# A change to a kernel

A Trainium2 kernel in raw Bass. Each change is traced through the code before it is run; then its result is given, and at the end why.

## The inputs

From the reference program:

~~~python
D_MODEL = 1024
BATCH = 1
SEQ = 256
DEPTH = 2
N_META = 16
EPS = 1e-6
SSD_D_INNER = 2 * D_MODEL
SSD_HEAD_DIM = 64
SSD_HEADS = SSD_D_INNER // SSD_HEAD_DIM
SSD_GROUPS = 8
SSD_HPG = SSD_HEADS // SSD_GROUPS
SSD_STATE = 128
SSD_CONV = 4
SSD_CHUNK = 128
SSD_CONV_DIM = SSD_D_INNER + 2 * SSD_GROUPS * SSD_STATE
SSD_IN_DIM = SSD_D_INNER + SSD_CONV_DIM + SSD_HEADS
MLA_HEADS = 16
MLA_NOPE = 64
MLA_ROPE = 32
MLA_V = 64
MLA_QK = MLA_NOPE + MLA_ROPE
MLA_Q_RANK = 384
MLA_KV_RANK = 256
MLA_IN_DIM = MLA_Q_RANK + MLA_KV_RANK + MLA_ROPE
ROPE_THETA = 10000.0
ATTN_BLOCK = 128
D_FF = 4 * D_MODEL
N_SSD_LAYERS = (DEPTH + 1) // 2
N_MLA_LAYERS = DEPTH // 2
N_MEM = 256
RMS_EPS = 1e-6
N_SUBNORMS = 6
ML_HEADS = 4
ML_QK_DIM = D_MODEL // 2 // ML_HEADS
ML_V_DIM = D_MODEL // ML_HEADS
ML_CHUNK = 64
ML_GATE_CAP = 15.0
ML_IN_WIDTH = 2 * ML_HEADS * ML_QK_DIM + 2 * D_MODEL + 2 * ML_HEADS
SB_HEADS = 16
SB_HEAD_DIM = D_MODEL // SB_HEADS
SB_BLOCK = 128
XA_HEADS = 4
def setup_inputs(seed=0):
    out = dict(first_inputs(seed))
    for name, value in second_inputs(seed + 1).items():
        if name != "x":
            out[name + "_2"] = value
    return out
def setup_inputs(seed=0):
    import zlib
    import numpy as np
    out = dict(_drawn_inputs(seed))
    spreads = {}
    factors = {'ssd_norm': 2.672,
     'mla_q_a_norm': 8.0,
     'mla_kv_a_norm': 8.0,
     'mla_q_norm': 8.0,
     'mla_k_norm': 8.0,
     'mem_norm_gain_2': 28.159,
     'ml_head_gain_2': 51.136,
     'norm_gains_2': 4.818}
    for name, (base, spread) in spreads.items():
        noise = np.random.default_rng([zlib.crc32(name.encode()), seed]).standard_normal(out[name].shape)
        drawn = base * np.exp(spread * noise) if base else spread * noise
        out[name] = __import__('jax').numpy.asarray(drawn.astype(out[name].dtype))
    for name, factor in factors.items():
        out[name] = (out[name] * factor).astype(out[name].dtype)
    return out
~~~

## The kernel

This version passes the check below. Parts that the changes do not touch are left out, as marked.

~~~python
from contextlib import ExitStack
import concourse.bass as bass
from concourse import mybir
ALU = mybir.AluOpType
ACT = mybir.ActivationFunctionType
AX = mybir.AxisListType
F32 = mybir.dt.float32
F32R = mybir.dt.float32r
T1 = 272
T2 = 256
NMETA = 16
TILES = [(0, 16), (16, 128), (144, 128)]
LATENT = (3, 4, 5, 0, 1, 2)
QUART = [(0, 6), (6, 6), (12, 5), (17, 5)]
# ... lines 15 to 17 left out
_at = 0
for _n, _w in [("eps", 1), ("one", 1), ("lnmix", 16), ("ones", 128), ("ident", 128), ("tri", 128), ("convw", 128),
# ... lines 20 to 26 stand in the diff
    _at += _w
NCOL = _at
NFIRST = COLS["ntge"][0]
KC = {
# ... lines 31 to 37 left out
NWS = 4
LEAD = 3
LEAD_LO = 2
def make_plan():
# ... lines 42 to 44 left out
    def mlp(l):
        up = [[(f"up{l}", 0, 8 * q + j) for j in range(8)] for q in range(4)]
        down = [[(f"down{l}", q, m) for m in range(8)] for q in range(4)]
# ... lines 48 to 55 stand in the diff
    def out(name, fill):
        return [(name, 0, m) for m in range(8)] + fill
# ... lines 58 to 69 left out
PLAN = make_plan()
AT = {b: i for i, b in enumerate(PLAN)}
# ... lines 72 to 89 left out
    def then_inc(self, sem, n):
        return self
class Queue:
    def __init__(self, eng):
        self.eng, self.seen, self.i, self.fed, self.tab, self.root = eng, {}, 0, 0, "", None
    def wait_ge(self, sem, n):
        if self.eng is None:
            return
        assert n >= 1, sem.name
        if self.seen.get(sem.name, 0) < n:
            self.seen[sem.name] = n
            self.eng.wait_ge(sem, n)
    def block(self, name, r, m):
        i = self.i
        assert PLAN[i] == (name, r, m), (PLAN[i], name, r, m)
        self.i += 1
        return i
    def matmul(self, o, l, r, start, stop, skip=False):
        return self.eng.matmul(o, l, r, start=start, stop=stop, skip_group_check=skip) if self.eng else Nothing()
    def transpose(self, o, i, ident):
        return self.eng.transpose(o, i, ident) if self.eng else Nothing()
    def activation(self, o, i, f, scale=1.0, bias=0.0, accum=None):
        if self.eng is None:
            return Nothing()
        if accum is None:
            return self.eng.activation(o, i, f, bias=bias, scale=scale)
        return self.eng.activation(o, i, f, bias=bias, scale=scale, accum_out=accum)
# ... lines 117 to 121 left out
    def tt(self, o, a, b, op):
        return self.eng.tensor_tensor(o, a, b, op) if self.eng else Nothing()
    def ts(self, o, a, s1, op0, s2=None, op1=None):
        if self.eng is None:
            return Nothing()
        if op1 is None:
            return self.eng.tensor_scalar(o, a, s1, None, op0)
        return self.eng.tensor_scalar(o, a, s1, s2, op0, op1)
    def stt(self, o, a, s, b, op0, op1):
        if self.eng is None:
            return Nothing()
        return self.eng.scalar_tensor_tensor(out=o, in0=a, scalar=s, in1=b, op0=op0, op1=op1)
    def copy(self, o, a):
        return self.eng.tensor_copy(o, a) if self.eng else Nothing()
    def recip(self, o, a):
        return self.eng.reciprocal(o, a) if self.eng else Nothing()
    def red(self, o, a, op, negate):
        return self.eng.tensor_reduce(o, a, AX.X, op, negate=negate) if self.eng else Nothing()
    def scan(self, o, a, b, v, op0, op1):
        return self.eng.tensor_tensor_scan(o, a, b, v, op0, op1) if self.eng else Nothing()
    def mset(self, o, v):
        return self.eng.memset(o, v) if self.eng else Nothing()
    def dma(self, o, i):
        return self.eng.dma_start(o, i) if self.eng else Nothing()
def bc(ap, n):
    return ap.unsqueeze(1).broadcast_to([ap.shape[0], n, ap.shape[1]])
def bl(ap, n):
    return ap.unsqueeze(2).broadcast_to([ap.shape[0], ap.shape[1], n])
def build_program(nc, cpack, xin, memin, W, out):
    with ExitStack() as ctx:
        def sb(name, shape, dt=F32):
            return ctx.enter_context(nc.sbuf_tensor(name, shape, dt))
        def sem(name):
            return ctx.enter_context(nc.semaphore(name))
        sigs = []
        def sig(name):
            sigs.append(Sig(sem(name)))
            return sigs[-1]
        cp = sb("cp", [128, NCOL])
        def cc(name, i=0, w=None, p0=0, p1=128):
            a, full = COLS[name]
            return cp[p0:p1, a + i:a + i + (full - i if w is None else w)]
# ... lines 164 to 166 left out
        ASH = sb("ASH", [128, 16, T1], F32R)
        ASL = sb("ASL", [128, 16, T1], F32R)
        RAW = sb("RAW", [128, NRAW, 1024])
        WH = sb("WH", [128, NWS, 1024], F32R)
        WL = sb("WL", [128, NWS, 1024], F32R)
        SCR = sb("SCR", [128, 16128])
        Rbuf = sb("Rbuf", [128, 6, T1])
        SQ = sb("SQ", [128, 8, T1])
        TMP = sb("TMP", [128, 8, T1])
        MX2 = sb("MX2", [128, 16])
        RM = sb("RM", [128, T2])
        banks = [ctx.enter_context(nc.psum_tensor(f"pb{i}", [128, 512], F32)) for i in range(8)]
        SUMS = banks[7]
        RST, RPO, RR2, RKV, RG0, RG1 = range(6)
        def row(n, T):
            return Rbuf[:, n, 0:T]
        at = [0]
# ... lines 184 to 200 left out
        hi, lo = sig("w_high"), sig("w_low")
        use = sig("block_done")
        evd, eva = sig("evicted_dve"), sig("evicted_act")
        high, hn = sig("hn_high"), sig("hn_low")
        square, pair, summed = sig("square"), sig("pair_added"), sig("squares_summed")
        lnr, rough, nw, rms = sig("ln_of_sum"), sig("rms_rough"), sig("newton_step"), sig("rms_done")
        ah, al = sig("as_high"), sig("as_low")
# ... lines 208 to 217 left out
        def dve_split(q, i):
            while q.fed < min(i + LEAD_LO + 1, len(PLAN)):
                j = q.fed
                q.fed += 1
                n = KC[PLAN[j][0]] * 128
                q.wait_ge(*hi[j])
                q.tt(WL[:, j % NWS, 0:n], RAW[:, j % NRAW, 0:n], WH[:, j % NWS, 0:n].bitcast(F32),
                     ALU.subtract).then_inc(*lo(j))
        def load(q, j):
            name, r, m = PLAN[j]
            if j >= NRAW:
                q.wait_ge(*lo[j - NRAW])
            q.dma(RAW[:, j % NRAW, 0:KC[name] * 128], W[name][r, m]).then_inc(s_raw[j % NRAW], 16)
        def bank_of(i):
            name, r, m = PLAN[i]
            return banks[m // 2 % 2 if name == "wqb" else i % 3]
# ... lines 234 to 241 stand in the diff
            elif i >= 3:
                q.wait_ge(*(eva if PLAN[i - 3][0] in ("up0", "up1", "wk") else evd)[i - 3])
        def pe_block(q, name, r, m, T, xs):
# ... lines 245 to 253 stand in the diff
                q.wait_ge(*ready)
                q.matmul(o, wh, xh, k == 0, False)
                q.matmul(o, wh, xl, False, False)
# ... lines 257 to 259 left out
        def act_block(q, name, r, m, T):
            i = q.block(name, r, m)
            act_split(q, i)
            return i, bank_of(i)[:, 0:T]
        def dve_block(q, name, r, m, T):
            i = q.block(name, r, m)
            dve_split(q, i)
            return i, bank_of(i)[:, 0:T]
        def hn_chunks(key):
            T = NORMS[key][3]
            return [(HNH[:, c, 0:T], HNL[:, c, 0:T], hn[key, c]) for c in range(8)]
        def as_chunks(tag, c0, n, T, by=1):
            return [(ASH[:, c0 + c, 0:T], ASL[:, c0 + c, 0:T], al[tag, c // by]) for c in range(n)]
# ... lines 273 to 303 left out
        def act_table(q, key, r, T, D, free=None):
# ... lines 305 to 335 left out
        def act_part(q, tag, c, dst, src, free, *ready, scale=1.0):
            for w in ready:
                q.wait_ge(*w)
            if free:
                q.wait_ge(*free)
            q.activation(dst, src, ACT.Copy, scale).then_inc(*ah(tag, c))
        def dve_part(q, tag, c, dst, src, h):
            q.wait_ge(*ah[tag, c])
            q.tt(dst, src, h.bitcast(F32), ALU.subtract).then_inc(*al(tag, c))
# ... lines 345 to 364 left out
        ident, tap, tanh, silu = sig("conv_base"), sig("conv_tap"), sig("tanh"), sig("silu")
# ... lines 366 to 892 left out
        at[0] = 0
        ql = carve(5, T1)
        kpr = carve(2, T1)
        Kt = carve(16, T1)
        vtk = carve(2, 1024)
        vmt = carve(8, 128)
        Qt = carve(2, 512)
# ... lines 900 to 912 stand in the diff
        IDR = sb("IDR", [128, 128], F32R)
        CMR = sb("CMR", [128, 128], F32R)
        QSQ = SQ[:, 0:4, :].rearrange("p a b -> p (a b)")[:, 0:1024].rearrange("p (a b) -> p a b", b=512)
        SC = 96 ** -0.5
        maskr = sig("mask_rounded")
# ... lines 918 to 937 stand in the diff
        def pe_kv_roots(q):
            q.wait_ge(*rms["mla"])
            for c in range(2):
                q.wait_ge(*square["kv", c])
                t = q.matmul(SUMS[:, 0:T1], cc("ones"), SQ[:, 3 + c, 0:T1], c == 0, c == 1)
            t.then_inc(*summed("kv"))
# ... lines 944 to 950 left out
        def pe_q_roots(q):
            q.wait_ge(*rms["col", "kv"])
            for n in range(2):
                for j in range(3):
                    q.wait_ge(*square["q", j])
                    t = q.matmul(banks[5][:, n:n + 1], SQ[:, 5 + j, QTILES[n]:QTILES[n] + 128], cc("i384"), j == 0, j == 2)
# ... lines 957 to 963 stand in the diff
        def pe_values(q):
            i0, i1 = q.block("wv", 0, 0), q.block("wv", 0, 1)
            for k in range(2):
                q.wait_ge(*al["meta", k])
                q.wait_ge(*lo[(i0, i1)[k]])
            for v in range(6):
# ... lines 970 to 973 left out
                for k, i in enumerate((i0, i1)):
# ... lines 975 to 979 left out
                    wh, wl = WH[:, i % NWS, 512 * f:512 * f + 512], WL[:, i % NWS, 512 * f:512 * f + 512]
# ... lines 981 to 985 left out
                if v < 5:
# ... lines 987 to 1030 stand in the diff
                q.wait_ge(*kw[h])
                if p:
                    q.wait_ge(*ex[h - 2])
                else:
                    q.wait_ge(*vev[5])
                for n, (c0, w) in enumerate(SEGS):
                    o = 256 * e + 128 * n
                    qry = Qt[:, p % 2, o:o + 128]
                    if e:
                        q.matmul(b[:, c0:c0 + w], qry, Kt[:, h, 0:w], n == 0, False, True)
# ... lines 1041 to 1064 stand in the diff
            for n in range(2):
                c = p_columns(1, n, -32)
                t = q.transpose(banks[6][0:32, 256 + 128 * n:384 + 128 * n], P[:, c:c + 32], cc("ident"))
            t.then_inc(*tp2(p))
        def pe_outputs(q, p):
            o = banks[7]
            if p:
                q.wait_ge(*al["o", p - 1])
            else:
# ... lines 1074 to 1096 stand in the diff
                pe_block(q, "mlain", 0, j, T1, xs)
                if n == 0:
                    pe_rest(q, "mla", T1)
                if n == 3:
                    pe_kv_roots(q)
# ... lines 1102 to 1132 stand in the diff
                     scale=cc("qan", j, 1) if j < 3 else cc("kvan", j - 3, 1))
            if j > 2:
# ... lines 1135 to 1140 left out
            q.activation(SQ[:, s, 0:T1], ql[:, j, :], ACT.Square).then_inc(*square(key, c))
        def act_columns(q, key, c0, n):
            q.wait_ge(*rcs[key])
# ... lines 1144 to 1153 stand in the diff
                    act_table(q, "mla", row(RST, T1), T1, 1024, r2[0])
                if j < 5:
                    act_lat(q, j)
                else:
                    q.wait_ge(*evd[AT["mlain", 0, 5]])
                    q.activation(kpr[64:96, 1, :], kpr[64:96, 0, :], ACT.Square).then_inc(*ksq(0))
                if n == 3:
                    act_table(q, "kv", row(RKV, T1), T1, 256)
# ... lines 1162 to 1219 stand in the diff
                act_norm(q, "mlp1", m, evd[i], use[AT["mlain", 0, 2]])
        def dve_low_lat(q, j):
            q.wait_ge(*ah["lat", j])
            q.stt(ASL[:, j, 0:T1], ql[:, j, :], cc("qan", j, 1) if j < 3 else cc("kvan", j - 3, 1),
                  ASH[:, j, 0:T1].bitcast(F32), ALU.mult, ALU.subtract).then_inc(*al("lat", j))
            if j > 2:
                q.wait_ge(*ah["meta", j - 3])
                q.stt(LML[:, j - 3, :].rearrange("p (a b) -> p a b", b=16),
# ... lines 1228 to 1245 stand in the diff
            n, f = divmod(v, 2)
            b = banks[VBANK[v]]
            q.wait_ge(*(vps[v] if v < 5 else use[AT["wv", 0, 1]]))
            q.wait_ge(*rms["col", "kv"])
            if n == 0:
                q.stt(vmt[0:32, 4 * f:4 * f + 4, :], b[0:32, :].rearrange("p (a b) -> p a b", b=128), RC[0:32, 2:3],
# ... lines 1252 to 1257 stand in the diff
            for n, j in enumerate(LATENT):
                i, b = dve_block(q, "mlain", 0, j, T1)
                if n == 0:
                    dve_newton(q, "mla", R, SUMS[:, 0:T1], 1024, rough["mla"])
                    q.wait_ge(*rms["mla"])
# ... lines 1263 to 1266 left out
                else:
                    q.tt(kpr[64:128, 0, :], b[64:128, :], R[64:128, :], ALU.mult).then_inc(*evd(i))
# ... lines 1269 to 1365 stand in the diff
                q.wait_ge(*xadd[0, 3, m])
                q.tt(X[:, m, NMETA:T1], X[:, m, NMETA:T1], b, ALU.add).then_inc(*evd(i))
# ... lines 1368 to 1375 stand in the diff
        Y = carve(8, T2)
# ... lines 1377 to 1523 left out
        at[0] = base
# ... lines 1525 to 1813 left out
        at[0] = base
# ... lines 1815 to 2060 left out
        at[0] = base
# ... lines 2062 to 2281 left out
        block = ctx.enter_context(nc.Block())
# ... lines 2283 to 2297 left out
def kernel(**inputs):
# ... lines 2299 to 2306 left out
    def padded(w, m, at=0):
# ... lines 2308 to 2357 left out
    def put(name, a, i=0, p0=0):
        c = COLS[name][0] + i
        C[p0:p0 + a.shape[0], c:c + a.shape[1]] = a
# ... lines 2361 to 2372 left out
    one = np.ones((128, 128), np.float32)
# ... lines 2374 to 2378 left out
    sel = np.zeros((128, 30), np.float32)
    sel[0:64, 14] = 1.0
    sel[64:128, 15] = 1.0
    put("sel2", sel)
    bdm = np.zeros((128, 128), np.float32)
# ... lines 2384 to 2389 stand in the diff
    ang = (np.arange(T1, dtype=np.float32)[:, None] * inv[None, :]).astype(np.float32)
    put("cs", np.concatenate([np.ones((64, T1), np.float32), np.cos(ang).T, np.cos(ang).T, -np.sin(ang).T,
# ... lines 2392 to 2432 left out
~~~

## The check

Each version is built for the chip and then run in the instruction-level simulator with its race detector on. The run must end, and the outputs must be finite and agree with the reference within bounds. A version can fail by a data race, a semaphore race, a deadlock, NaN or inf, wrong values, a read of memory that it has not written, or a refusal by the build. The simulator fills memory that was never written with NaN and refuses most reads of bytes that still belong to an earlier tile.

## Change 1, to the kernel above

~~~diff
--- before.py
+++ after.py
@@ -20,7 +20,7 @@
                ("convb", 32), ("dtb", 1), ("alog", 1), ("ssdd", 16), ("ssdn", 16), ("lnmlp", 16),
                ("ntge", 128), ("nones", 128),
                ("m384", 384), ("s384", 384), ("n384", 384), ("cmask", 128), ("sel2", 30), ("bdm", 128),
-               ("i384", 1), ("i256", 1), ("cs", 272), ("onerow", 256),
+               ("i384", 1), ("i256", 1), ("rsel", 16), ("cs", 272), ("onerow", 256),
                ("qan", 3), ("kvan", 2), ("qn", 1), ("kn", 1), ("kn1", 1), ("memn", 8), ("ng", 96), ("gatb", 1),
                ("hg", 8)]:
     COLS[_n] = (_at, _w)
@@ -48,8 +48,8 @@
         return up[0] + up[1] + down[0] + up[2] + down[1] + up[3] + down[2] + down[3]
     p += mlp(0)
     p += [("mlain", 0, j) for j in LATENT]
-    p += [("wk", 0, c) for c in range(8)] + [("wv", 0, k) for k in range(2)]
-    p += [("wqb", 0, h) for h in range(16)]
+    p += [("wk", 0, c) for c in range(8)] + [("wqb", 0, h) for h in range(2)] + [("wv", 0, k) for k in range(2)]
+    p += [("wqb", 0, h) for h in range(2, 16)]
     p += [("mlao", 0, m) for m in range(8)]
     p += mlp(1)
     xkv = [[(f"xkv{l}", 0, m) for m in range(16)] for l in range(2)]
@@ -234,8 +234,11 @@
         def pe_bank_free(q, i):
             name, r, m = PLAN[i]
             if name == "wqb":
-                if m % 2 == 0:
-                    q.wait_ge(*(qsq[m // 2 - 2] if m > 3 else eva[AT["wk", 0, 7]]))
+                if m > 3:
+                    if m % 2 == 0:
+                        q.wait_ge(*qsq[m // 2 - 2])
+                else:
+                    q.wait_ge(*eva[AT["wk", 0, 7]])
             elif name == "mlao" and m < 3:
                 q.wait_ge(*qsq[7])
                 q.wait_ge(*kw[15])
@@ -245,9 +248,11 @@
             i = q.block(name, r, m)
             pe_bank_free(q, i)
             q.wait_ge(*lo[i])
+            pe_chunks(q, i, T, xs, 0, KC[name])
+        def pe_chunks(q, i, T, xs, k0, k1):
             o = bank_of(i)[:, 0:T]
-            kc = KC[name]
-            for k in range(kc):
+            kc = KC[PLAN[i][0]]
+            for k in range(k0, k1):
                 xh, xl, ready = xs[k]
                 wh = WH[:, i % NWS, k * 128:(k + 1) * 128]
                 wl = WL[:, i % NWS, k * 128:(k + 1) * 128]
@@ -900,13 +905,12 @@
         RC = carve(8)
         RK = carve(2, T1)
         PP = carve(2, 832)
-        PT1 = carve(512)
-        PT2 = carve(512)
-        OTk = carve(256)
+        PT1 = carve(2, 512)
+        PT2 = carve(2, 512)
         MX = carve(2, 16)
         RH = carve(2, 12)
-        RKH = sb("RKH", [16, T1], F32R)
-        RKL = sb("RKL", [16, T1], F32R)
+        RKP = sb("RKP", [48, T1], F32R)
+        RSEL = sb("RSEL", [48, 16], F32R)
         LMH = sb("LMH", [128, 2, 32], F32R)
         LML = sb("LML", [128, 2, 32], F32R)
         SQM = sb("SQM", [128, 2, 128])
@@ -918,20 +922,19 @@
         rc, rcs = sig("latent_rms"), sig("latent_sums")
         kpe, kfill = sig("k_rope"), sig("k_rope_filled")
         ksq = sig("k_rope_squared")
-        kev, ksp = sig("k_evicted"), sig("k_summed")
-        rkd, rka = sig("k_root_dve"), sig("k_root_act")
+        ksp = sig("k_summed")
+        rkz, rkd, rka = sig("k_root_cleared"), sig("k_root_dve"), sig("k_root_act")
         vps, vev = sig("v_ps"), sig("v_evicted")
         qd, qsq = sig("q_roped"), sig("q_squared")
         csum, qss, lnq, rq, rh = sig("q_sums"), sig("q_ss"), sig("q_ln"), sig("q_rough"), sig("q_root")
         bk, kw = sig("k_root_ps"), sig("k_weighed")
         score, mxd, mbd, ex = sig("scores"), sig("row_max"), sig("max_scaled"), sig("p_exp")
-        tp1, tp2, pt1, pt2 = sig("p_tps"), sig("p_tps_rest"), sig("p_copied"), sig("p_copied_rest")
-        pv, rsd, on, ot = sig("pv_ps"), sig("sum_recip"), sig("o_normed"), sig("o_transposed")
+        rsd, nrm = sig("sum_recip"), sig("p_normed")
+        tp1, tp2, pt1, pt2, ptm = sig("p_tps"), sig("p_tps_rest"), sig("p_copied"), sig("p_copied_rest"), sig("p_copied_meta")
+        pv = sig("pv_ps")
         QTILES = (16, 144)
-        SEGS = ((0, 144), (144, 272))
+        SEGS = ((272, 144), (0, 272))
         VBANK = (3, 4, 6, 3, 4, 6)
-        def pairs(t):
-            return [p if 0 <= p < 8 else None for p in (t, t - 1, t - 2, t - 3)]
         def p_columns(e, n, k0):
             w = SEGS[n][1]
             return 288 * n + w * e + 16 * e + k0
@@ -957,7 +960,7 @@
             t.then_inc(*rcs("q"))
         def pe_ksum(q, c):
             if c == 0:
-                q.wait_ge(*rms["kv"])
+                q.wait_ge(*kpe["inverse"])
             q.wait_ge(*eva[AT["wk", 0, c]])
             t = q.matmul(SUMS[0:16, 0:T1], cc("sel2", 14 - 2 * c, 16), SQ[:, c % 3, 0:T1], c == 0, c == 7)
             t.then_inc(*ksp(c))
@@ -987,44 +990,44 @@
                     t.then_inc(*vps(v))
                 else:
                     t.then_inc(*use(i1))
-        def pe_queries(q, p):
-            for e in range(2):
-                name, r, m = "wqb", 0, 2 * p + e
-                i = q.block(name, r, m)
-                pe_bank_free(q, i)
-                q.wait_ge(*lo[i])
-                o = bank_of(i)[:, 256 * e:256 * e + 256]
-                for k in range(3):
-                    wh = WH[:, i % NWS, k * 128:(k + 1) * 128]
-                    wl = WL[:, i % NWS, k * 128:(k + 1) * 128]
-                    q.wait_ge(*al["lat", k])
-                    q.matmul(o, wh, ASH[:, k, NMETA:T1], k == 0, False)
-                    q.matmul(o, wh, ASL[:, k, NMETA:T1], False, False)
-                    t = q.matmul(o, wl, ASH[:, k, NMETA:T1], False, k == 2)
-                t.then_inc(*use(i))
+                if v == 3:
+                    pe_key_root(q, 0)
+        def pe_query(q, h):
+            i = q.block("wqb", 0, h)
+            pe_bank_free(q, i)
+            q.wait_ge(*lo[i])
+            o = bank_of(i)[:, h % 2 * 256:h % 2 * 256 + 256]
+            for k in range(3):
+                wh = WH[:, i % NWS, k * 128:(k + 1) * 128]
+                wl = WL[:, i % NWS, k * 128:(k + 1) * 128]
+                q.wait_ge(*al["lat", k])
+                q.matmul(o, wh, ASH[:, k, NMETA:T1], k == 0, False)
+                q.matmul(o, wh, ASL[:, k, NMETA:T1], False, False)
+                t = q.matmul(o, wl, ASH[:, k, NMETA:T1], False, k == 2)
+            t.then_inc(*use(i))
         def pe_query_sums(q, p):
             q.wait_ge(*qsq[p])
             if p:
-                q.wait_ge(*kw[2 * p - 1])
+                q.wait_ge(*ex[2 * p - 2])
             else:
-                q.wait_ge(*eva[AT["wk", 0, 7]])
+                q.wait_ge(*vev[3])
             for e in range(2):
                 for n in range(2):
                     c = 2 * e + n
-                    t = q.matmul(banks[2][:, 300 + c:301 + c],
+                    t = q.matmul(banks[3][:, 500 + c:501 + c],
                                  QSQ[0:96, p % 2, 256 * e + 128 * n:256 * e + 128 * n + 128], cc("ones", 0, 1, 0, 96),
                                  True, True)
             t.then_inc(*csum(p))
         def pe_key_root(q, h):
-            if h % 2 == 0:
-                q.wait_ge(*qss[h // 2])
+            if h:
+                q.wait_ge(*kw[h - 1])
             else:
-                q.wait_ge(*kw[h - 1])
-            q.wait_ge(*rkd["low"])
-            sel = IDR[0:16, h:h + 1].broadcast_to([16, 128])
-            q.matmul(banks[2][:, 0:T1], sel, RKH[0:16, :], True, False)
-            q.matmul(banks[2][:, 0:T1], sel, RKL[0:16, :], False, True).then_inc(*bk(h))
+                q.wait_ge(*eva[AT["wk", 0, 7]])
+                q.wait_ge(*rkd["low"])
+            q.matmul(banks[2][:, 0:T1], RSEL[:, h:h + 1].broadcast_to([48, 128]), RKP[:, :], True, True).then_inc(*bk(h))
         def pe_scores(q, p):
+            q.wait_ge(*qd[p])
+            q.wait_ge(*qss[p])
             for e in range(2):
                 h = 2 * p + e
                 b = banks[3 + e]
@@ -1041,24 +1044,26 @@
                     else:
                         q.matmul(b[:, c0:c0 + w - 16], qry, Kt[:, h, 16:w], n == 0, False, True)
                         q.matmul(b[:, c0 + w - 16:c0 + w], qry, Kt[:, h, 0:16], False, False, True)
-                for n, (c0, w) in enumerate(SEGS):
-                    c1 = c0 + w - 16 * (1 - e)
-                    t = q.matmul(b[:, c1 - 128:c1], IDR[:, :], CMR[:, :], False, True, True)
-                t.then_inc(*score(h))
+                c1 = 128 + 16 * e
+                d = b[:, c1:c1 + 288].rearrange("p (a k) -> p a k", a=2)[:, :, 0:128]
+                q.matmul(d, IDR[:, :], bc(CMR[:, :], 2), False, True, True).then_inc(*score(h))
         def pe_transposed(q, p):
             P = PP[:, p % 2, :]
+            q.wait_ge(*nrm[p])
             if p:
                 q.wait_ge(*pt1[p - 1])
             else:
                 q.wait_ge(*rkd["ss"])
             for e in range(2):
-                q.wait_ge(*ex[2 * p + e])
-                for n, (c0, w) in enumerate(SEGS):
+                for n in range(2):
                     c = p_columns(e, n, 0)
                     t = q.transpose(banks[5][:, 256 * e + 128 * n:256 * e + 128 * n + 128], P[:, c:c + 128], cc("ident"))
             t.then_inc(*tp1(p))
+        def pe_transposed_rest(q, p):
+            P = PP[:, p % 2, :]
             if p:
                 q.wait_ge(*pt2[p - 1])
+                q.wait_ge(*ptm[p - 1])
             for e in range(2):
                 c = p_columns(e, 1, 128)
                 q.transpose(banks[6][:, 128 * e:128 * e + 128], P[:, c:c + 128], cc("ident"))
@@ -1074,23 +1079,18 @@
                 q.wait_ge(*rkd["sums"])
             q.wait_ge(*pt1[p])
             q.wait_ge(*pt2[p])
+            q.wait_ge(*ptm[p])
             q.wait_ge(*vev[5])
-            for n in range(2):
-                q.matmul(o[:, 128 * n:128 * n + 128], PT2[0:32, 256 + 128 * n:384 + 128 * n], vmt[0:32, p, :], True, False,
-                         True)
-                for e in range(2):
-                    vc = 128 * p + 64 * e
-                    ov = o[:, 128 * n + 64 * e:128 * n + 64 * e + 64]
-                    t = q.matmul(ov, PT1[:, 256 * e + 128 * n:256 * e + 128 * n + 128], vtk[:, 0, vc:vc + 64], False, n == 0,
-                                 True)
-                    if n:
-                        t = q.matmul(ov, PT2[:, 128 * e:128 * e + 128], vtk[:, 1, vc:vc + 64], False, True, True)
+            q.matmul(o[:, 0:256], vmt[0:32, p, :], PT2[0:32, p % 2, 256:512], True, False, True)
+            for e in range(2):
+                vc = 128 * p + 64 * e
+                q.matmul(o[64 * e:64 * e + 64, 0:256], vtk[:, 0, vc:vc + 64], PT1[:, p % 2, 256 * e:256 * e + 256], False,
+                         False, True)
+            for e in range(2):
+                vc = 128 * p + 64 * e
+                t = q.matmul(o[64 * e:64 * e + 64, 128:256], vtk[:, 1, vc:vc + 64], PT2[:, p % 2, 128 * e:128 * e + 128],
+                             False, True, True)
             t.then_inc(*pv(p))
-        def pe_out_transposed(q, p):
-            q.wait_ge(*on[p])
-            for n in range(2):
-                t = q.transpose(banks[7][:, 256 + 128 * n:384 + 128 * n], OTk[:, 128 * n:128 * n + 128], cc("ident"))
-            t.then_inc(*ot(p))
         def pe_mla(q):
             xs = hn_chunks("mla")
             for n, j in enumerate(LATENT):
@@ -1102,31 +1102,57 @@
             lx = as_chunks("lat", 0, 5, T1)
             for c in range(8):
                 pe_block(q, "wk", 0, c, T1, lx[3:5])
-                if c == 0:
+                if c == 4:
                     pe_q_roots(q)
-                else:
+                if c:
                     pe_ksum(q, c - 1)
+            pe_query(q, 0)
             pe_ksum(q, 7)
+            pe_query(q, 1)
             pe_values(q)
-            for t in range(11):
-                new, sc, pr, out = pairs(t)
-                if new is not None:
-                    pe_queries(q, new)
-                if out is not None:
-                    pe_out_transposed(q, out)
-                if pr is not None:
-                    pe_transposed(q, pr)
-                if sc is not None:
-                    pe_scores(q, sc)
-                if new is not None:
-                    pe_query_sums(q, new)
-                    pe_key_root(q, 2 * new)
-                if pr is not None:
-                    pe_outputs(q, pr)
-                if new is not None:
-                    pe_key_root(q, 2 * new + 1)
-            for m in range(8):
-                pe_block(q, "mlao", 0, m, T2, as_chunks("o", 8, 8, T2))
+            pe_query_sums(q, 0)
+            pe_key_root(q, 1)
+            for t in range(8):
+                pe_scores(q, t)
+                if t < 7:
+                    pe_query(q, 2 * t + 2)
+                if t:
+                    pe_transposed(q, t - 1)
+                if t < 7:
+                    pe_query(q, 2 * t + 3)
+                if t:
+                    pe_transposed_rest(q, t - 1)
+                if t < 7:
+                    pe_key_root(q, 2 * t + 2)
+                if t > 1:
+                    pe_outputs(q, t - 2)
+                if t < 7:
+                    pe_query_sums(q, t + 1)
+                    pe_key_root(q, 2 * t + 3)
+            ox = as_chunks("o", 8, 8, T2)
+            first = []
+            for m in range(3):
+                first.append(q.block("mlao", 0, m))
+            def part(m, k0, k1):
+                if k0 == 0:
+                    pe_bank_free(q, first[m])
+                    q.wait_ge(*lo[first[m]])
+                pe_chunks(q, first[m], T2, ox, k0, k1)
+            part(0, 0, 5)
+            pe_outputs(q, 6)
+            part(1, 0, 5)
+            part(0, 5, 6)
+            pe_transposed(q, 7)
+            pe_transposed_rest(q, 7)
+            part(1, 5, 6)
+            part(2, 0, 6)
+            pe_outputs(q, 7)
+            for m in range(3):
+                part(m, 6, 7)
+            for m in range(3):
+                part(m, 7, 8)
+            for m in range(3, 8):
+                pe_block(q, "mlao", 0, m, T2, ox)
                 pe_feed(q, "mlp1", m, T2, al["o", 7])
         def act_lat(q, j):
             act_part(q, "lat", j, ASH[:, j, 0:T1], ql[:, j, :], use[AT["down0", 2, 7]], evd[AT["mlain", 0, j]],
@@ -1144,10 +1170,41 @@
             q.activation(RC[:, c0:c0 + n], banks[5][:, c0:c0 + n], ACT.Ln, 1.0, cc("eps")).then_inc(*lnr("col", key))
             q.wait_ge(*lnr["col", key])
             q.activation(RC[:, c0:c0 + n], RC[:, c0:c0 + n], ACT.Exp, -0.5).then_inc(*rough("col", key))
+        def act_query_squares(q, p):
+            q.wait_ge(*qd[p])
+            if p > 1:
+                q.wait_ge(*csum[p - 2])
+            elif p == 0:
+                q.wait_ge(*ksp[7])
+            q.activation(QSQ[0:96, p % 2, :], banks[p % 2][0:96, :], ACT.Square).then_inc(*qsq(p))
+        def act_exp(q, p, e):
+            P, M, r = PP[:, p % 2, :], MX[:, p % 2, :], RH[:, p % 2, :]
+            q.wait_ge(*mbd[p, e])
+            if p > 1:
+                q.wait_ge(*tp2[p - 2])
+            for n, (c0, w) in enumerate(SEGS):
+                c = 2 * e + n
+                o = 288 * n + w * e
+                a = q.activation(P[:, o:o + w], banks[3 + e][:, c0:c0 + w], ACT.Exp, r[:, 8 + c:9 + c], M[:, 4 + c:5 + c],
+                                 M[:, 8 + c:9 + c])
+            a.then_inc(*ex(2 * p + e))
+        def act_transposed(q, p):
+            q.wait_ge(*tp1[p])
+            if p > 1:
+                q.wait_ge(*pv[p - 2])
+            q.activation(PT1[:, p % 2, :], banks[5][:, :], ACT.Copy).then_inc(*pt1(p))
+        def act_transposed_meta(q, p):
+            q.wait_ge(*tp2[p])
+            if p > 1:
+                q.wait_ge(*pv[p - 2])
+            q.activation(PT2[0:32, p % 2, 256:512], banks[6][0:32, 256:512], ACT.Copy).then_inc(*ptm(p))
+        def act_out(q, p):
+            act_part(q, "o", p, ASH[:, 8 + p, 0:T2], banks[7][:, 0:256], use[AT["down0", 3, 7]], pv[p])
         def act_mla(q):
             q.table(LOGS)
             q.activation(IDR[:, :], cc("ident"), ACT.Copy).then_inc(*maskr("ident"))
             q.activation(CMR[:, :], cc("cmask"), ACT.Copy).then_inc(*maskr("mask"))
+            q.activation(RSEL[:, :], cc("rsel", 0, 16, 0, 48), ACT.Copy).then_inc(*maskr("selectors"))
             for n, j in enumerate(LATENT):
                 act_block(q, "mlain", 0, j, T1)
                 if n == 0:
@@ -1162,58 +1219,50 @@
                     act_columns(q, "kv", 2, 3)
             for c in range(8):
                 i, b = act_block(q, "wk", 0, c, T1)
-                if c == 0:
+                if c == 5:
                     act_columns(q, "q", 0, 2)
-                q.wait_ge(*kev[2 * c + 1])
+                q.wait_ge(*evd[i])
+                q.activation(Kt[0:64, 2 * c + 1, :], b[64:128, :], ACT.Copy)
                 if c > 2:
                     q.wait_ge(*ksp[c - 3])
                 q.activation(SQ[:, c % 3, 0:T1], b, ACT.Square).then_inc(*eva(i))
+            for e in range(2):
+                act_block(q, "wqb", 0, e, T2)
             act_block(q, "wv", 0, 0, 512)
             q.wait_ge(*rkd["ss"])
             q.activation(RK[0:16, 0, :], RK[0:16, 1, :], ACT.Ln, 1.0 / 96, cc("eps", 0, 1, 0, 16)).then_inc(*lnr("rk"))
             q.wait_ge(*lnr["rk"])
             q.activation(RK[0:16, 0, :], RK[0:16, 0, :], ACT.Exp, -0.5).then_inc(*rough("rk"))
-            q.wait_ge(*rms["rk"])
-            q.activation(RKH[0:16, :], RK[0:16, 0, :], ACT.Copy).then_inc(*rka("high"))
+            act_query_squares(q, 0)
+            q.wait_ge(*rkd["times_kv"])
+            q.wait_ge(*rkz[0])
+            q.activation(RKP[0:16, :], RK[0:16, 1, :], ACT.Copy).then_inc(*rka("high"))
             act_block(q, "wv", 0, 1, 512)
-            for t in range(11):
-                new, sc, pr, out = pairs(t)
-                if new is not None:
-                    for e in range(2):
-                        act_block(q, "wqb", 0, 2 * new + e, T2)
-                if out is not None:
-                    act_part(q, "o", out, ASH[:, 8 + out, 0:T2], banks[7][:, 256:512], use[AT["down0", 3, 7]], ot[out])
-                if new is not None:
-                    q.wait_ge(*qd[new])
-                    if new > 1:
-                        q.wait_ge(*csum[new - 2])
-                    q.activation(QSQ[0:96, new % 2, :], banks[new % 2][0:96, :], ACT.Square).then_inc(*qsq(new))
-                if pr is not None:
-                    q.wait_ge(*tp1[pr])
-                    if pr:
-                        q.wait_ge(*pv[pr - 1])
-                    q.activation(PT1[:, :], banks[5][:, :], ACT.Copy).then_inc(*pt1(pr))
-                    q.wait_ge(*tp2[pr])
-                    q.activation(PT2[:, 0:256], banks[6][:, 0:256], ACT.Copy)
-                    q.activation(PT2[0:32, 256:512], banks[6][0:32, 256:512], ACT.Copy).then_inc(*pt2(pr))
-                if sc is not None:
-                    P, M, r = PP[:, sc % 2, :], MX[:, sc % 2, :], RH[:, sc % 2, :]
-                    q.wait_ge(*mbd[sc])
-                    if sc > 1:
-                        q.wait_ge(*tp2[sc - 2])
-                    for e in range(2):
-                        for n, (c0, w) in enumerate(SEGS):
-                            c = 2 * e + n
-                            o = 288 * n + w * e
-                            a = q.activation(P[:, o:o + w], banks[3 + e][:, c0:c0 + w], ACT.Exp, r[:, 8 + c:9 + c],
-                                             M[:, 4 + c:5 + c], M[:, 8 + c:9 + c])
-                        a.then_inc(*ex(2 * sc + e))
-                if new is not None:
-                    r = RH[:, new % 2, :]
-                    q.wait_ge(*qss[new])
-                    q.activation(r[:, 4:8], r[:, 0:4], ACT.Ln, 1.0 / 96, cc("eps")).then_inc(*lnq(new))
-                    q.wait_ge(*lnq[new])
-                    q.activation(r[:, 4:8], r[:, 4:8], ACT.Exp, -0.5).then_inc(*rq(new))
+            for t in range(8):
+                r = RH[:, t % 2, :]
+                q.wait_ge(*qss[t])
+                q.activation(r[:, 4:8], r[:, 0:4], ACT.Ln, 1.0 / 96, cc("eps")).then_inc(*lnq(t))
+                q.wait_ge(*lnq[t])
+                q.activation(r[:, 4:8], r[:, 4:8], ACT.Exp, -0.5).then_inc(*rq(t))
+                if t > 2:
+                    act_out(q, t - 3)
+                if t < 7:
+                    act_block(q, "wqb", 0, 2 * t + 2, T2)
+                act_exp(q, t, 0)
+                if t:
+                    act_transposed(q, t - 1)
+                if t < 7:
+                    act_query_squares(q, t + 1)
+                act_exp(q, t, 1)
+                if t:
+                    act_transposed_meta(q, t - 1)
+                if t < 7:
+                    act_block(q, "wqb", 0, 2 * t + 3, T2)
+            act_out(q, 5)
+            act_out(q, 6)
+            act_transposed(q, 7)
+            act_transposed_meta(q, 7)
+            act_out(q, 7)
             q.table(LOGS)
             for m in range(8):
                 i, b = act_block(q, "mlao", 0, m, T2)
@@ -1228,18 +1277,28 @@
                       ql[:, j, 0:16].unsqueeze(1).broadcast_to([128, 2, 16]), cc("kvan", j - 3, 1),
                       LMH[:, j - 3, :].bitcast(F32).rearrange("p (a b) -> p a b", b=16), ALU.mult,
                       ALU.subtract).then_inc(*al("meta", j - 3))
-        def dve_rope_keys(q):
+        def dve_rope_keys(q, k):
             v = TMP[64:96, 0, 0:T1]
-            q.wait_ge(*ksq[0])
-            q.ts(kpr[64:128, 0, :], kpr[64:128, 0, :], cc("kn", 0, 1, 64, 128), ALU.mult).then_inc(*kpe("gain"))
-            q.wait_ge(*kpe["gain"])
-            q.tt(v, kpr[96:128, 0, :], cc("cs", 0, T1, 96, 128), ALU.mult).then_inc(*kpe("sin"))
-            q.tt(kpr[64:96, 0, :], kpr[64:96, 0, :], cc("cs", 0, T1, 64, 96), ALU.mult).then_inc(*kpe("cos"))
-            q.wait_ge(*kpe["cos"])
-            q.wait_ge(*rcs["kv"])
-            q.tt(kpr[64:96, 1, :], kpr[64:96, 0, :], v, ALU.add).then_inc(*kpe("turned"))
-            q.wait_ge(*kpe["turned"])
-            q.copy(kpr[96:128, 1, :], kpr[64:96, 1, :]).then_inc(*kpe("twice"))
+            w = TMP[64:128, 1, 0:T1]
+            if k == 0:
+                q.wait_ge(*rms["kv"])
+                q.stt(w, SUMS[64:128, 0:T1], 256 * 1e-6, row(RKV, T1)[64:128, :], ALU.add, ALU.mult).then_inc(*kpe("inverse"))
+                q.wait_ge(*ksq[0])
+                q.ts(kpr[64:128, 0, :], kpr[64:128, 0, :], cc("kn", 0, 1, 64, 128), ALU.mult).then_inc(*kpe("gain"))
+            elif k == 1:
+                q.wait_ge(*kpe["gain"])
+                q.tt(v, kpr[96:128, 0, :], cc("cs", 0, T1, 96, 128), ALU.mult).then_inc(*kpe("sin"))
+                q.tt(kpr[64:96, 0, :], kpr[64:96, 0, :], cc("cs", 0, T1, 64, 96), ALU.mult).then_inc(*kpe("cos"))
+            elif k == 2:
+                q.wait_ge(*kpe["cos"])
+                q.wait_ge(*rcs["kv"])
+                q.tt(kpr[64:96, 1, :], kpr[64:96, 0, :], v, ALU.add).then_inc(*kpe("turned"))
+                q.wait_ge(*kpe["turned"])
+                q.copy(kpr[96:128, 1, :], kpr[64:96, 1, :]).then_inc(*kpe("twice"))
+            elif k == 3:
+                q.wait_ge(*kpe["twice"])
+                q.wait_ge(*kpe["inverse"])
+                q.stt(kpr[64:128, 1, :], kpr[64:128, 1, :], 1.0 / 256, w, ALU.mult, ALU.mult).then_inc(*kpe("scaled"))
         def dve_columns(q, key, c0, n):
             dve_newton(q, ("col", key), RC[:, c0:c0 + n], banks[5][:, c0:c0 + n], 1, rough["col", key])
         def dve_value(q, v):
@@ -1252,6 +1311,53 @@
                       bc(cc("bdm", 0, 128, 0, 32), 4), ALU.mult, ALU.mult).then_inc(*vev(v))
             else:
                 q.ts(vtk[:, n - 1, 512 * f:512 * f + 512], b[:, :], RC[:, 2 + n:3 + n], ALU.mult).then_inc(*vev(v))
+        def dve_query(q, p):
+            q.wait_ge(*use[AT["wqb", 0, 2 * p + 1]])
+            if p > 1:
+                q.wait_ge(*score[2 * p - 3])
+            q.stt(Qt[:, p % 2, :].rearrange("p (e t) -> p e t", e=2),
+                  banks[p % 2][:, :].rearrange("p (e t) -> p e t", e=2), cc("qn"), bc(cc("cs", NMETA, T2), 2),
+                  ALU.mult, ALU.mult).then_inc(*qd(p))
+        def dve_weigh_key(q, h):
+            q.wait_ge(*kfill[h // 2])
+            q.wait_ge(*bk[h])
+            q.stt(Kt[:, h, :], Kt[:, h, :], cc("kn1"), banks[2][:, 0:T1], ALU.mult, ALU.mult).then_inc(*kw(h))
+        def dve_root(q, p):
+            r = RH[:, p % 2, :]
+            q.wait_ge(*csum[p])
+            q.wait_ge(*rc["squared"])
+            if p > 1:
+                q.wait_ge(*ex[2 * p - 3])
+                q.wait_ge(*mbd[p - 2, 1])
+            q.tt(r[:, 0:4].rearrange("p (e n) -> p e n", n=2),
+                 banks[3][:, 500:504].rearrange("p (e n) -> p e n", n=2), bc(RC[:, 5:7], 2), ALU.mult).then_inc(*qss(p))
+            dve_newton(q, ("q", p), r[:, 4:8], r[:, 0:4], 96, rq[p])
+            q.wait_ge(*rms["q", p])
+            q.stt(r[:, 8:12].rearrange("p (e n) -> p e n", n=2), r[:, 4:8].rearrange("p (e n) -> p e n", n=2), SC,
+                  bc(RC[:, 0:2], 2), ALU.mult, ALU.mult).then_inc(*rh(p))
+        def dve_max(q, p, e):
+            M, r = MX[:, p % 2, :], RH[:, p % 2, :]
+            if p > 1:
+                q.wait_ge(*rsd[p - 2])
+            q.wait_ge(*score[2 * p + e])
+            for n, (c0, w) in enumerate(SEGS):
+                q.red(M[:, 2 * e + n:2 * e + n + 1], banks[3 + e][:, c0:c0 + w], ALU.max, True).then_inc(*mxd(p, e, n))
+            q.wait_ge(*mxd[p, e, 1])
+            q.wait_ge(*rh[p])
+            q.tt(M[:, 4 + 2 * e:6 + 2 * e], M[:, 2 * e:2 * e + 2], r[:, 8 + 2 * e:10 + 2 * e], ALU.mult).then_inc(*mbd(p, e))
+        def dve_transposed(q, p):
+            q.wait_ge(*tp2[p])
+            if p > 1:
+                q.wait_ge(*pv[p - 2])
+            q.copy(PT2[:, p % 2, 0:256], banks[6][:, 0:256]).then_inc(*pt2(p))
+        def dve_recip(q, p):
+            M = MX[:, p % 2, :]
+            q.wait_ge(*ex[2 * p + 1])
+            if p > 1:
+                q.wait_ge(*nrm[p - 2])
+            q.recip(M[:, 12:16], M[:, 8:12]).then_inc(*rsd(p))
+        def dve_out(q, p):
+            dve_part(q, "o", p, ASL[:, 8 + p, 0:T2], banks[7][:, 0:256], ASH[:, 8 + p, 0:T2])
         def dve_mla(q):
             dve_norm(q, "mla", 7)
             R = row(RST, T1)
@@ -1269,97 +1375,63 @@
                 if n == 4:
                     dve_newton(q, "kv", row(RKV, T1), SUMS[:, 0:T1], 256, rough["kv"])
                     dve_columns(q, "kv", 2, 3)
-            dve_rope_keys(q)
+            kv16 = row(RKV, T1)[0:16, :]
             for c in range(8):
                 i, b = dve_block(q, "wk", 0, c, T1)
-                if c == 0:
+                q.wait_ge(*use[i])
+                q.copy(Kt[0:64, 2 * c, :], b[0:64, :]).then_inc(*evd(i))
+                dve_rope_keys(q, c)
+                if c == 5:
                     dve_columns(q, "q", 0, 2)
                     q.wait_ge(*rms["col", "q"])
                     q.tt(RC[:, 5:7], RC[:, 0:2], RC[:, 0:2], ALU.mult).then_inc(*rc("squared"))
-                q.wait_ge(*use[i])
-                q.wait_ge(*rms["kv"])
-                for e in range(2):
-                    q.tt(Kt[0:64, 2 * c + e, :], b[64 * e:64 * e + 64, :], row(RKV, T1)[64 * e:64 * e + 64, :],
-                         ALU.mult).then_inc(*kev(2 * c + e))
-            for k in range(2):
-                dve_block(q, "wv", 0, k, 512)
-            kv16 = row(RKV, T1)[0:16, :]
-            q.tt(RK[0:16, 1, :], kv16, kv16, ALU.mult).then_inc(*rkd("kv_squared"))
+                if c == 4:
+                    q.tt(RK[0:16, 1, :], kv16, kv16, ALU.mult).then_inc(*rkd("kv_squared"))
+            for e in range(2):
+                dve_block(q, "wqb", 0, e, T2)
             q.wait_ge(*rkd["kv_squared"])
             q.wait_ge(*ksp[7])
             q.tt(RK[0:16, 1, :], RK[0:16, 1, :], SUMS[0:16, 0:T1], ALU.mult).then_inc(*rkd("sums"))
             q.wait_ge(*rkd["sums"])
             q.tt(RK[0:16, 1, :], RK[0:16, 1, :], banks[5][0:16, 16:16 + T1], ALU.add).then_inc(*rkd("ss"))
+            dve_block(q, "wv", 0, 0, 512)
+            dve_query(q, 0)
+            dve_newton(q, "rk", RK[0:16, 0, :], RK[0:16, 1, :], 96, rough["rk"])
+            q.wait_ge(*rms["rk"])
+            q.tt(RK[0:16, 1, :], RK[0:16, 0, :], kv16, ALU.mult).then_inc(*rkd("times_kv"))
+            dve_block(q, "wv", 0, 1, 512)
             dve_value(q, 0)
-            dve_newton(q, "rk", RK[0:16, 0, :], RK[0:16, 1, :], 96, rough["rk"])
-            dve_value(q, 1)
             q.wait_ge(*rka["high"])
-            q.tt(RKL[0:16, :], RK[0:16, 0, :], RKH[0:16, :].bitcast(F32), ALU.subtract).then_inc(*rkd("low"))
-            for v in range(2, 6):
+            q.tt(RKP[32:48, :], RK[0:16, 1, :], RKP[0:16, :].bitcast(F32), ALU.subtract).then_inc(*rkd("low"))
+            for v in range(1, 4):
                 dve_value(q, v)
-            for t in range(11):
-                new, sc, pr, out = pairs(t)
-                if new is not None:
-                    for e in range(2):
-                        i, b = dve_block(q, "wqb", 0, 2 * new + e, T2)
-                if sc is not None:
-                    r = RH[:, sc % 2, :]
-                    dve_newton(q, ("q", sc), r[:, 4:8], r[:, 0:4], 96, rq[sc])
-                    q.wait_ge(*rms["q", sc])
-                    q.stt(r[:, 8:12].rearrange("p (e n) -> p e n", n=2), r[:, 4:8].rearrange("p (e n) -> p e n", n=2), SC,
-                          bc(RC[:, 0:2], 2), ALU.mult, ALU.mult).then_inc(*rh(sc))
-                if new is not None:
-                    q.wait_ge(*use[i])
-                    if new > 1:
-                        q.wait_ge(*score[2 * new - 3])
-                    q.stt(Qt[:, new % 2, :].rearrange("p (e t) -> p e t", e=2),
-                          banks[new % 2][:, :].rearrange("p (e t) -> p e t", e=2), cc("qn"), bc(cc("cs", NMETA, T2), 2),
-                          ALU.mult, ALU.mult).then_inc(*qd(new))
-                if out is not None:
-                    dve_part(q, "o", out, ASL[:, 8 + out, 0:T2], banks[7][:, 256:512], ASH[:, 8 + out, 0:T2])
-                if sc is not None:
-                    M, r = MX[:, sc % 2, :], RH[:, sc % 2, :]
-                    if sc > 1:
-                        q.wait_ge(*rsd[sc - 2])
-                    for e in range(2):
-                        q.wait_ge(*score[2 * sc + e])
-                        for n, (c0, w) in enumerate(SEGS):
-                            q.red(M[:, 2 * e + n:2 * e + n + 1], banks[3 + e][:, c0:c0 + w], ALU.max,
-                                  True).then_inc(*mxd(sc, e, n))
-                    q.wait_ge(*mxd[sc, 1, 1])
-                    q.wait_ge(*rh[sc])
-                    q.tt(M[:, 4:8], M[:, 0:4], r[:, 8:12], ALU.mult).then_inc(*mbd(sc))
-                if new is not None:
-                    r = RH[:, new % 2, :]
-                    q.wait_ge(*csum[new])
-                    q.wait_ge(*rc["squared"])
-                    if new > 1:
-                        q.wait_ge(*ex[2 * new - 3])
-                        q.wait_ge(*mbd[new - 2])
-                    q.tt(r[:, 0:4].rearrange("p (e n) -> p e n", n=2),
-                         banks[2][:, 300:304].rearrange("p (e n) -> p e n", n=2), bc(RC[:, 5:7], 2),
-                         ALU.mult).then_inc(*qss(new))
-                    if new == 0:
-                        q.wait_ge(*kfill[0])
-                    h = 2 * new
-                    q.wait_ge(*bk[h])
-                    q.stt(Kt[:, h, :], Kt[:, h, :], cc("kn1"), banks[2][:, 0:T1], ALU.mult, ALU.mult).then_inc(*kw(h))
-                if pr is not None:
-                    M = MX[:, pr % 2, :]
-                    q.wait_ge(*ex[2 * pr + 1])
-                    q.recip(M[:, 12:16], M[:, 8:12]).then_inc(*rsd(pr))
-                    q.wait_ge(*rsd[pr])
-                    q.wait_ge(*pv[pr])
-                    if pr:
-                        q.wait_ge(*ot[pr - 1])
-                    q.tt(OTk[:, :].rearrange("p (n e v) -> p n e v", n=2, e=2),
-                         banks[7][:, 0:256].rearrange("p (n e v) -> p n e v", n=2, e=2),
-                         M[:, 12:16].rearrange("p (e n) -> p n e", n=2).unsqueeze(3).broadcast_to([128, 2, 2, 64]),
-                         ALU.mult).then_inc(*on(pr))
-                if new is not None:
-                    h = 2 * new + 1
-                    q.wait_ge(*bk[h])
-                    q.stt(Kt[:, h, :], Kt[:, h, :], cc("kn1"), banks[2][:, 0:T1], ALU.mult, ALU.mult).then_inc(*kw(h))
+            dve_weigh_key(q, 0)
+            for v in range(4, 6):
+                dve_value(q, v)
+            dve_weigh_key(q, 1)
+            for t in range(8):
+                dve_root(q, t)
+                if t > 2:
+                    dve_out(q, t - 3)
+                if t < 7:
+                    dve_block(q, "wqb", 0, 2 * t + 2, T2)
+                else:
+                    dve_split(q, AT["mlao", 0, 0])
+                for e in range(2):
+                    dve_max(q, t, e)
+                if t < 7:
+                    dve_query(q, t + 1)
+                if t:
+                    dve_transposed(q, t - 1)
+                if t < 7:
+                    dve_weigh_key(q, 2 * t + 2)
+                    dve_block(q, "wqb", 0, 2 * t + 3, T2)
+                    dve_weigh_key(q, 2 * t + 3)
+                dve_recip(q, t)
+            dve_out(q, 5)
+            dve_out(q, 6)
+            dve_transposed(q, 7)
+            dve_out(q, 7)
             for m in range(8):
                 i, b = dve_block(q, "mlao", 0, m, T2)
                 q.wait_ge(*use[i])
@@ -1368,8 +1440,18 @@
                 if m:
                     dve_norm(q, "mlp1", m - 1)
         def pool_mla(q):
-            q.wait_ge(*kpe["twice"])
-            q.copy(Kt[64:128, :, :], bc(kpr[64:128, 1, :], 16)).then_inc(*kfill(0))
+            q.mset(RKP[:, :].bitcast(F32), 0.0).then_inc(*rkz(0))
+            q.wait_ge(*kpe["scaled"])
+            for p in range(8):
+                q.copy(Kt[64:128, 2 * p:2 * p + 2, :], bc(kpr[64:128, 1, :], 2)).then_inc(*kfill(p))
+            for p in range(8):
+                P = PP[:, p % 2, :]
+                r = MX[:, p % 2, 12:16].rearrange("p (e n) -> p n e", n=2)
+                q.wait_ge(*rsd[p])
+                for n, (c0, w) in enumerate(SEGS):
+                    d = P[:, 288 * n:288 * n + 2 * w].rearrange("p (e k) -> p e k", e=2)
+                    t = q.tt(d, d, bl(r[:, n, :], w), ALU.mult)
+                t.then_inc(*nrm(p))
             for m in range(8):
                 pool_pair(q, "mlp1", m, T2)
         at[0] = 0
@@ -2384,6 +2466,10 @@
     bdm[0:16, 0:64] = 1.0
     bdm[16:32, 64:128] = 1.0
     put("bdm", bdm)
+    rsel = np.zeros((48, 16), np.float32)
+    rsel[0:16] = np.eye(16)
+    rsel[32:48] = np.eye(16)
+    put("rsel", rsel)
     put("i384", np.full((128, 1), 1.0 / 384, np.float32))
     put("i256", np.full((128, 1), 1.0 / 256, np.float32))
     inv = (1.0 / (np.float32(10000.0) ** (np.arange(0, 32, 2, dtype=np.float32) / np.float32(32)))).astype(np.float32)
~~~

### Trace

1. The hunks, in order.
- `COLS`: new constant `rsel`, 16 columns.
- `PLAN`: `wqb` 0 and 1 move ahead of `wv` 0 and 1.
- `pe_bank_free`: `wqb` m ≤ 3 waits `eva[wk 7]`; even m > 3 waits `qsq[m//2-2]`.
- `pe_chunks` is split out of `pe_block`.
- `PT1` and `PT2` are doubled, `OTk` goes; `RKP` [48,T1] and `RSEL` [48,16] are new, F32R.
- Signals: `rkz`, `nrm`, `ptm` added; `kev`, `on`, `ot` removed; `SEGS` becomes ((272,144),(0,272)).
- `pe_ksum` waits `kpe["inverse"]`.
- `pe_query` per head; query sums move to `banks[3][:, 500:504]`; one key-root matmul on `banks[2]`.
- One mask matmul; transposes wait `nrm`; outputs land transposed in `banks[7][:, 0:256]`.
- New loops on PE, ACT and DVE; `mlao` 0 to 2 in parts; ACT and DVE both read the `wk` bank.
- Pool: memset of `RKP`, eight `kfill` copies, normalising `PP`.
- Host: `rsel` is filled.

2. Weight slots. In `PLAN`, a = `wqb` 0, then `wqb` 1 = a+1, `wv` 0 = a+2, `wv` 1 = a+3, `wqb` 2 = a+4. `pe_values` waits `lo[a+3]`. The DVE call `dve_block(q, "wv", 0, 0, 512)` feeds up to a+4, so it waits `hi[a+4]`. Slot (a+4)%4 was held by `wqb` 0, which PE finishes before `pe_values`, so no cycle forms. `act_split` is left out. For `mlao`, `dve_split(q, AT["mlao", 0, 0])` at t = 7 feeds `lo` for `mlao` 2 before `part(2, 0, 6)` needs it.

3. Banks 0 and 1 under `wqb`. `bank_of` gives `banks[m//2 % 2]`. Head 0 waits `eva[wk 7]`; ACT squares in order and waits `evd[i]` first, so all `wk` readers are finished. Head 2 writes `banks[1]`, whose last readers are `wk` evictions. Head 4 writes `banks[0]` behind `qsq[0]`, which follows `qd[0]`. Head 5 has no wait of its own but follows head 4 on PE, and its readers wait `use[wqb 5]`. The `wk` bank itself: ACT waits `evd[i]` before its copy, so DVE and ACT do not meet on it.

4. Bank 3, columns 500:504. Scores fill 0:272 and 272:416. `pe_query_sums(0)` waits `vev[3]`, the last value read of bank 3 (`VBANK[3] = 3`). For p = 1 it waits `ex[0]`, which follows `mbd[0, 0]` and so the DVE maxima of head 0; for p = 7, `ex[12]`. `pe_scores(p)` waits `qss[p]`, so DVE has read the sums before the first score matmul writes the bank. ACT's read of bank 3 for head 2p comes after `mbd[p, 0]`, later than `qss[p]` on DVE. This bank is ordered.

5. Mask geometry. e = 0: c1 = 128, span 128:416, halves of 144, blocks 128:256 and 272:400. By the old formula `c0 + w - 16`, the blocks end at 256 and 400. e = 1: c1 = 144, blocks 144:272 and 288:416, which end at `c0 + w`. Both match. Only n = 0 has `start`, and every masked column was written before, so the mask adds.

6. `RKP` and `RSEL`. Pool zeroes `RKP`; ACT waits `rkz[0]` before writing 0:16; DVE writes 32:48 behind `rka["high"]`; PE waits `rkd["low"]`. The subtraction reads both inputs from quadrant 0. `RSEL` is written near the head of `act_mla`, and `rka["high"]` comes later on ACT's queue. The Trainium skill (PSUM — Partial Sum Buffer) calls the ScalarE queue strict FIFO. Whether a Pool memset through a `bitcast(F32)` view is accepted ahead of a float32r matmul, the Trainium skill does not say.

7. Key scaling. `RKV` is rsqrt(S/256 + eps). `w` = (S + 256e-6)·RKV = 256/RKV; times 1/256 gives 1/RKV. The rope rows carry 1/RKV and the root carries RKV, so they cancel, while the unscaled nope rows gain RKV. `SUMS` is read for `inverse` before `pe_ksum(0)` overwrites it, by its new wait. `w` is `TMP[64:128, 1]`; the scratch of `dve_newton` is left out.

8. Who orders the ACT copy into `Kt[0:64, 2c+1]`? It has no increment, but the following Square increments `eva(i)`. `dve_weigh_key(h)` waits `bk[h]`, and `bk[0]` follows `eva[wk 7]`. The chain holds through ACT's queue.

9. `MX`. Pool reads `MX[:, p%2, 12:16]` behind `rsd[p]`; `dve_recip` waits `nrm[p-2]`. ACT's accumulate into 8:12 follows `mbd[p, e]`, which follows `rsd[p-2]`. `PP` rewrites wait `tp2[p-2]`, which follows `nrm[p-2]` on PE.

10. Bank 7 and the loop for cycles. At PE trip t, `pe_outputs(t-2)` waits `al["o", t-3]`. DVE issues `dve_out(t-3)` in trip t after `dve_root(t)`, needing `rq[t]` and `ah["o", t-3]`. ACT issues both at the top of trip t; `pv[t-3]` came in PE trip t-1. Trip 2: `pe_outputs(0)` waits `rkd["sums"]`, `pt1[0]`, `pt2[0]`, `ptm[0]`, all from trip 1. In trip t, `pe_key_root(2t+2)` waits `kw[2t+1]` from DVE trip t-1; `pe_key_root(2t+3)` waits `kw[2t+2]`, behind `dve_transposed(t-1)`, whose `tp2[t-1]` PE already gave. `pe_transposed(t-1)` waits `nrm[t-1]`, fed by `rsd[t-1]` at the end of DVE trip t-1, needing only earlier PE work. Tail: `part(0, 0, 5)` needs `al["o", 4]` from trip 7; `pe_outputs(6)` needs `al["o", 5]`, issued just after the loop; `pe_outputs(7)` needs `al["o", 6]`, `pt1[7]`, `pt2[7]`, `ptm[7]`, each behind PE work issued earlier. No cycle appears.

11. Bank 6 has two readers. `dve_transposed(p)` waits `tp2[p]` and `pv[p-2]`, then copies `banks[6][:, 0:256]`, all 128 partitions. `act_transposed_meta(p)` waits the same two signals and reads `banks[6][0:32, 256:512]`. Before the change ACT made both reads. Does anything order them now? For p = 0, trip 1: ACT's read follows `act_exp(1, 1)`, which waited `mbd[1, 1]`. DVE issues `mbd(1, 1)`, then `dve_query(2)`, then `dve_transposed(0)`, so ACT's wait covers only DVE work before that copy. In the other direction, DVE's waits before the copy reach `rq[1]` and `qsq`-derived signals, all earlier on ACT than the meta read; `ex[3]` is waited only afterwards, and precedes the meta read anyway. Neither `pt2` nor `ptm` is waited by the other engine. For p = 7, both reads follow `tp2[7]` directly. The columns are disjoint, but both touch quadrant 0 of bank 6. The Trainium skill (PSUM — Partial Sum Buffer) states that any two engines on one bank and quadrant at once raise a collision, ScalarE read against VectorE read included, even on disjoint columns. This is an unordered bank conflict in all eight pairs.

12. Operands. `pe_outputs` writes partitions 64e:64e+64 without `start` after one `start` matmul over 128 partitions and columns 0:256, so all of them add. Pool touches SBUF only. `SCR` grows by 768 columns; its total cannot be formed.

13. Weighing. No cycle, unwritten read or wrong scale is found in the printed lines. The memset of step 6 is an open build question with no stated rule against it. The one fault shown is step 11: ACT and DVE read bank 6, quadrant 0, released by the same `tp2[p]`, with no edge between them on any schedule. The forecast is a PSUM bank conflict at pair 0, with some chance that two reads go unreported.

Verdict before the run: it fails with a data race (chance of passing: 36 in 100).

### Result

The version failed with a data race.

~~~text
RaceCondition: Serialization hazard (Pool instruction with Q7 core 0 reading SBUF partitions 64-79 then Pool instruction with Q7 core 4 reading SBUF partitions 64-79): the earlier instruction is Pool instruction #103 and engine Pool is only synchronized with Pool instructions through #97 when the current instruction issues; two Q7 cores both reading, or both writing, the same 16 SBUF partitions at the same time can corrupt data and hang the Pool engine (seen on trn2 hardware). Make the Pool engine wait for the earlier instruction's completion before it issues the current one.
Earlier instruction:
I-23633 :  PL TensorCopy out=[dt.float32@SCR_set+1037904:[[16128, 64], [1, 544]]] in=[dt.float32@SCR_set+1033824:[[16128, 64], [0, 2], [1, 272]]]  update:S[k_rope_filled]++1
Current instruction:
I-23635 :  PL TensorTensor wait:S[sum_recip]>=1 out=[dt.float32@SCR_set+10904:[[16128, 128], [1, 288]]] in=[dt.float32@SCR_set+10904:[[16128, 128], [1, 288]], dt.float32@SCR_set+14628:[[16128, 128], [2, 2], [0, 144]]] op=AluOpType.mult 
~~~

## Trying a fix

The earlier instruction, #103, is the last of the eight `kfill` copies: output offset 1037904 less 64·16128 is 5712, `Kt` head 14. It starts at partition 64, so Q7 core 0 serves 64-79. The current multiply covers 128 partitions of `PP` from 0, so core 4 serves 64-79. Its `rsd[0]` wait follows `dve_weigh_key` 2 and 3, which wait only `kfill[1]`; that is #97, leaving #98 to #103 open. The change set this off by putting the normalising loop behind the split copies. Pool must wait `kfill[7]` once between its loops; waiting in DVE would hold needless work. A further missing edge, step 11's, is mended too: ACT's bank 6 read waits `pt2[p]`, since `tp2[p]` releases both readers.

~~~diff
--- before.py
+++ after.py
@@ -1196,4 +1196,5 @@
         def act_transposed_meta(q, p):
             q.wait_ge(*tp2[p])
+            q.wait_ge(*pt2[p])
             if p > 1:
                 q.wait_ge(*pv[p - 2])
@@ -1445,4 +1446,5 @@
             for p in range(8):
                 q.copy(Kt[64:128, 2 * p:2 * p + 2, :], bc(kpr[64:128, 1, :], 2)).then_inc(*kfill(p))
+            q.wait_ge(*kfill[7])
             for p in range(8):
                 P = PP[:, p % 2, :]
~~~

Waiting for `kfill[7]` completes all eight copies before any multiply, and nothing later on Pool starts at partition 64. The `pt2[p]` wait puts ACT's bank 6 read behind DVE's. DVE reaches that copy through `use[wqb 2t+3]`, whose high weights ACT fed with `LEAD` 3 in an earlier `act_block`, so no cycle forms. No space is added. Left-out lines and faults that the early stop hid, such as wrong values, remain the risk. Chance of passing: 84 in 100.

The patched version passed the check.

The run confirms that the build accepts both waits and that they close no cycle; the version was not run on a chip. Waiting `kfill[7]` cures the fault. The `pt2[p]` wait was never tested alone, so neither run proves it needed; the collision rule that step 11 cites calls for it, since both reads touch quadrant 0 of bank 6. The forecast's "through `use[wqb 2t+3]`" fails at t = 7 and in the tail, which have no query; its `LEAD` argument guessed at left-out `act_split`, its "nothing later on Pool" at left-out lines.

## Why change 1 failed

The deciding rule is the message's: two Q7 cores must not read, or write, the same 16 partitions at once, even where the bytes are disjoint. The Trainium skill (GPSIMD Engine Reference) agrees that consecutive Pool instructions are no barrier between cores. Whether the cores meet on a chip depends on timing.

Before the change one Pool copy filled the rows, and `pool_mla` had no multiply behind it: its next Pool work was `pool_pair` for `mlp1`, likely held until far later by its left-out waits.

The trace in hindsight. The outcome was reached by a wrong cause. Step 11's bank 6 conflict decided it; the run stopped on Pool and does not show that conflict, which the patched version orders by `pt2[p]`.

Step 13, "The one fault shown is step 11": the printed `pool_mla` also leaves copies 2 to 7 unordered against the multiply. Steps 9 and 12 never checked Pool's neighbours.

Step 10, "all from trip 1": `rkd["sums"]` is given before the loop.

Step 12, "its total cannot be formed": the printed carves sum to 14672 of 16128.

Steps 2 and 7 rested on left-out `act_split`, `act_table` and `dve_newton`. Step 6's memset doubt is settled for the build: it was accepted.

To carry over. When a change puts a Pool instruction behind earlier Pool instructions that start at a different partition, and both read, or both write, some of the same partitions, check that a wait or an explicit drain on Pool before it reaches the completion of every such earlier one, even if the bytes differ. A wait that arrives through another engine covers an earlier instruction of the waiting engine only if that other engine had waited, directly or through a chain of waits, for that instruction or a later one.
